# A change to a kernel

A Trainium2 kernel in raw Bass. Each change is traced through the code before it is run; then its result is given, and at the end why.

## The inputs

From the reference program:

~~~python
D_MODEL = 1024
BATCH = 1
SEQ = 256
DEPTH = 1
N_HEADS = 8
HEAD_DIM = 64
ATTN_WIDTH = N_HEADS * HEAD_DIM
MOBA_BLOCK = 256
MOBA_TOPK = 3
MOBA_Q_CHUNK = 64
POOL_WINDOWS = (2, 4, 8, 16)
POOL_GROUPS = len(POOL_WINDOWS)
POOL_WIDTH = D_MODEL // 2
POOL_GROUP_WIDTH = POOL_WIDTH // POOL_GROUPS
N_BRANCHES = 2
IN_WIDTH = 3 * ATTN_WIDTH + POOL_WIDTH + N_BRANCHES * D_MODEL
REL_BUCKETS = 32
REL_MAX_DIST = 128
N_EXPERT_GROUPS = 4
EXPERTS_PER_GROUP = 8
N_EXPERTS = N_EXPERT_GROUPS * EXPERTS_PER_GROUP
EXPERT_TOPK = 2
D_EXPERT = D_MODEL // 2
N_MOD = 6
EPS = 1e-6
NEG_INF = -1e30
DEPTH_2 = 2
HGRN_WIDTH = D_MODEL // 4
HGRN_HEADS = HGRN_WIDTH // HEAD_DIM
HGRN_CHUNK = 64
FOURIER_WIDTH = D_MODEL // 4
FOURIER_GROUPS = FOURIER_WIDTH // HEAD_DIM
ATTN_WIDTH_2 = D_MODEL // 2
ATTN_HEADS = ATTN_WIDTH_2 // HEAD_DIM
MIX_WIDTH = HGRN_WIDTH + FOURIER_WIDTH + ATTN_WIDTH_2
DILATED_PATTERNS = ((128, 1), (512, 4), (2048, 16))
ROPE_THETA = 10000.0
D_FF = 4 * D_MODEL
def setup_inputs(seed=0):
    out = dict(first_inputs(seed))
    for name, value in second_inputs(seed + 1).items():
        if name != "x":
            out[name + "_2"] = value
    return out
def setup_inputs(seed=0):
    import zlib
    import numpy as np
    out = dict(_drawn_inputs(seed))
    spreads = {}
    factors = {'norm1_g': 3.507,
     'b_gate': 8.0,
     'rel_bias': 2.692,
     'b_router_group': 8.0,
     'b_router_expert': 6.841,
     'attn_norm_w_2': 3.903,
     'hgrn_lower_bounds_2': 4.699,
     'final_norm_w_2': 2.698}
    for name, (base, spread) in spreads.items():
        noise = np.random.default_rng([zlib.crc32(name.encode()), seed]).standard_normal(out[name].shape)
        drawn = base * np.exp(spread * noise) if base else spread * noise
        out[name] = jnp.asarray(drawn.astype(out[name].dtype))
    for name, factor in factors.items():
        out[name] = (out[name] * factor).astype(out[name].dtype)
    return out
~~~

## The kernel

This version passes the check below. Parts that the changes do not touch are left out, as marked.

~~~python
import concourse.bass as bass
import concourse.mybir as mybir
import numpy as np
from concourse.alu_op_type import AluOpType as ALU
F32 = mybir.dt.float32
I32 = mybir.dt.int32
ACT = mybir.ActivationFunctionType
AX = mybir.AxisListType
P = 128
D = 1024
S = 256
KC = D // P
ST = S // P
HEADS, DH = 8, 64
EPS = 1e-6
# ... lines 16 to 19 left out
NE = GROUPS * PER_GROUP
# ... lines 21 to 53 left out
def constants():
# ... lines 55 to 75 left out
    count = (dist <= 64) * 1 + (dist % 4 == 0) * 1 + (dist % 16 == 0) * 1
# ... lines 77 to 119 left out
PAIRS = NE // 2
RX = 4
def slots():
    slot, use, before, last, uses = [], [], [], {}, {}
    for t in range(N_TILES):
        n = (t - T_EXP) % (R + RX) if T_EXP <= t < T_LAYERS else t % R
        slot.append(n)
        use.append(uses.get(n, 0))
        before.append(last.get(n, -1))
        uses[n], last[n] = use[-1] + 1, t
    return slot, use, before
# ... lines 131 to 139 stand in the diff
        "ex_in ex_out decay pair_half_0 pair_half_1 far_out at_ready at_sum placed o_square o_scaled hg_ready rot_a rot_ready "
        "score_max score_exp prob_ready hid_ready").split()
class Count:
    def __init__(self, sem):
        self.sem, self.n = sem, 0
    def up(self, ins):
        ins.then_inc(self.sem, 1)
        self.n += 1
        return ins
# ... lines 149 to 151 left out
class G:
    def __init__(self, nc, ctx, dram, out):
        self.nc, self.dram, self.out = nc, dram, out
        sem = lambda n: ctx.enter_context(nc.semaphore(n))
        self.s = {n: sem(n) for n in SEMS}
        self.slot_filled = [sem(f"slot_filled_{i}") for i in range(R + RX)]
        self.bank_full = [sem(f"bank_full_{i}") for i in range(8)]
        self.bank_free = [sem(f"bank_free_{i}") for i in range(8)]
        self.step = Count(self.s["dve_step"])
        self.at = {}
        self.fills = [0] * 8
        self.turn = 0
# ... lines 164 to 173 left out
        self.small = fix("small", 64)
# ... lines 175 to 180 left out
        self.bank = [ctx.enter_context(nc.psum_tensor(f"bank{i}", [P, 512], F32)) for i in range(8)]
# ... lines 182 to 189 left out
    def p(self, name, a=0, n=None):
        lo, hi = PRM[name]
        return self.prm[:, lo + a:(lo + a + n) if n is not None else hi]
    def c(self, name, a=0, n=None):
        lo, hi = CST[name]
        if name == "hmask":
            return self.pool_a[:, a:a + n]
        return self.cst[:, lo + a:(lo + a + n) if n is not None else hi]
    def take(self, e, key, n=None):
        if n is None:
            n = self.cycle[self.turn % len(self.cycle)]
            self.turn += 1
        u = self.at[key] = Use(n, self.fills[n], self.bank[n][:, :])
        self.idle(e, n)
        self.fills[n] += 1
        return u
# ... lines 206 to 208 left out
    def full(self, e, *key):
        u = self.at[key]
        e.wait_ge(self.bank_full[u.n], u.use + 1)
        return u.ap
    def read(self, key, ins):
        return ins.then_inc(self.bank_free[self.at[key].n], 1)
    def evac(self, e, *key):
        u = self.at[key]
        e.wait_ge(self.bank_free[u.n], u.use + 1)
    def last(self, u, ins):
        return ins.then_inc(self.bank_full[u.n], 1)
# ... lines 220 to 222 left out
    def hand_back(self, ins):
        if self.owed:
            ins.then_inc(self.s["slots_freed"], 1)
            self.owed -= 1
        return ins
    def after(self, e):
        if self.step.n:
            e.wait_ge(self.step.sem, self.step.n)
# ... lines 231 to 233 left out
        self.add, self.causal, self.out, self.pbuf, self.ptbuf = add, causal, out, pbuf, ptbuf
        self.qk_ready, self.v_ready, self.first_score = qk_ready, v_ready, first_score
    def keys(self, qt):
        return (qt + 1) * P if self.causal else S
    def pieces(self):
        return [(kt, qt) for kt in range(ST) for qt in range(ST) if not (self.causal and kt > qt)]
# ... lines 240 to 245 stand in the diff
    v_off = g.top
    v = g.area("v1", 4 * S)
    g.q3, g.k3 = (t[:, :].rearrange("p (c t) -> p c t", c=4) for t in (q, k))
    g.v3, g.u3 = (t[:, :].rearrange("p (s f) -> p s f", s=ST) for t in (v, u))
# ... lines 250 to 256 left out
    g.rs, g.scr = g.area("rs1", S)[:, :], g.area("scr1", S)[:, :]
    mod_off = g.top
    g.mod = g.area("mod", 48)
    g.spread = g.gate[:, 3328:3328 + KC * 32].rearrange("p (k r) -> p k r", k=KC)
    g.cact, g.sc1, g.sc2 = (g.area(n, KC) for n in ("cact", "sc1", "sc2"))
# ... lines 262 to 264 left out
    g.sq = g.gate[:, 0:KC * S].rearrange("p (k t) -> p k t", k=KC)
    g.top = k_off
    W = NE + 2
# ... lines 268 to 271 left out
    rank, comb2 = g.area("rank", ST * W), g.area("comb2", ST * W)
    g.rank, g.comb = (a[:, :].rearrange("p (s e) -> p s e", s=ST) for a in (rank, comb2))
# ... lines 274 to 279 left out
    g.x_s, g.a_s, g.act = g.area("x_s", KC * 2 * SLOTS), g.area("a_s", EC * 2 * SLOTS), g.area("act", DE)
# ... lines 281 to 289 left out
    g.h_tok = g.h_t[:, :].rearrange("p (s d) -> p s d", s=ST)
# ... lines 291 to 303 left out
    g.xw = g.m_all[:, 0:KC * S].rearrange("p (k t) -> p k t", k=KC)
# ... lines 305 to 310 left out
    g.D = [near[:, (4 + 2 * dr) * S:(6 + 2 * dr) * S] for dr in range(2)]
# ... lines 312 to 343 left out
def slot_free(sp, g, t):
# ... lines 345 to 353 left out
    elif T_EXP <= old < T_LAYERS:
        n = old - T_EXP
        sp.wait_ge(g.s["col_b" if n % 2 else "col_a"], n // 2 + 1)
    else:
        sp.wait_ge(g.s["slots_freed"], len(OTHER_TILES) + old - T_LAYERS + 1)
def sp_program(sp, g):
# ... lines 360 to 365 left out
    sp.wait_ge(g.s["most_known"], 1)
# ... lines 367 to 378 left out
SQUARES = {0: 0, 1: 8, 2: 16, 3: 32, 4: 36, 5: 44, 6: 48}
RECIPS = {0: 1, 1: 2, 2: 4, 3: 5, 4: 6, 5: 7, 6: 8}
ROOTS = {0: 1, 1: 2, 2: 4, 3: 6, 4: 7, 5: 9, 6: 10}
def pe_norm(e, g, n, sq, per=1):
    u = g.take(e, ("ss", n))
    for k in range(KC):
        e.wait_ge(g.s["squares"], SQUARES[n] + k // per + 1)
        ins = e.matmul(u.ap[:, 0:S], g.c("ones"), sq[:, k, :], start=k == 0, stop=k == KC - 1)
        if k < KC - 1:
            g.hand_back(ins)
    g.last(u, ins)
ADDED = {3: 1, 4: 2, 5: 3}
def pe_norm_added(e, g, n):
    u = g.take(e, ("ss", n))
    e.wait_ge(g.s["sq_added"], ADDED[n])
    last = 0 if n == 4 else 1
    for k in range(last + 1):
        ins = e.matmul(u.ap[:, 0:S], g.c("ones"), g.sq2[:, k, :], start=k == 0, stop=k == last)
    g.last(u, ins)
def pe_norm_two(e, g):
    u = g.take(e, ("ss", 2))
    for n, sq in enumerate((g.sq2, g.sq3)):
        for k in range(KC):
            e.wait_ge(g.s["squares"], SQUARES[2] + 2 * k + n + 1)
            ins = e.matmul(u.ap[:, n * S:(n + 1) * S], g.c("ones"), sq[:, k, :], start=k == 0, stop=k == KC - 1)
# ... lines 404 to 411 stand in the diff
        if k < kc - 1:
            g.hand_back(ins)
    g.last(u, ins)
def pe_tokens(e, g, key, w, acts, ready):
    for tt in range(ST):
        u = g.take(e, (*key, tt))
        for k in range(KC):
            ready(k)
            ins = e.matmul(u.ap[:, 0:256], acts[:, k, tt * P:(tt + 1) * P], w[:, k * 256:(k + 1) * 256], start=k == 0, stop=k == KC - 1)
            if k < KC - 1:
                g.hand_back(ins)
        g.last(u, ins)
# ... lines 424 to 438 left out
def pe_mix(e, g, A, c):
# ... lines 440 to 442 left out
    for j in range(2):
# ... lines 444 to 446 left out
        ins = e.matmul(u.ap[lo:lo + DH, S - w:S], A.v[:, 1, hd * DH:(hd + 1) * DH], pt[:, S:S + w], start=False, stop=True)
        if j == 0:
            ins.then_inc(g.s["mix_half"], 1)
# ... lines 450 to 457 left out
def pe_ada_rows(e, g, i):
    w = g.filled(e, ada_tile(FRONT[i]))
    u = g.take(e, ("rows", i), 6 + i % 2)
# ... lines 461 to 467 left out
    g.last(u, ins)
def pe_ada_quarters(e, g, i):
    u = g.take(e, ("ada", FRONT[i]), 6 + i % 2)
# ... lines 471 to 478 stand in the diff
def pe_first(e, g, A):
    for n in ("prm_in", "cst_in"):
        e.wait_ge(g.s[n], 16)
    g.cycle, g.turn = range(6), 0
    pe_norm(e, g, 0, g.sq)
    qk = {}
    def part(j, ks):
        w = g.filled(e, in_tile(j))
        for jj in range(2):
            if ks[0] == 0:
                qk[j, jj] = g.take(e, ("qk", 2 * j + jj))
            u = qk[j, jj]
            for k in ks:
                h_ready(e, g, 0, k)
                ins = e.matmul(u.ap[:, 0:S], w[:, k * 256 + jj * P:k * 256 + (jj + 1) * P], g.h[:, k, :], start=k == 0, stop=k == KC - 1)
# ... lines 494 to 525 left out
    g.cycle, g.turn = range(8), 6
    ready = lambda k: h_ready(e, g, 0, k)
# ... lines 528 to 531 left out
    for j in range(4):
# ... lines 533 to 535 left out
        if j:
            pe_ada_step(e, g, 7 + j)
    pe_attention_step(e, g, A, 0)
    for j in range(8):
        w = g.filled(e, in_tile(8 + j))
        for jj in range(2):
            pe_chunk(e, g, ("gate", 2 * j + jj), w, jj, 256, KC, g.h, ready)
        g.owed += 1
        pe_ada_step(e, g, 11 + j)
        pe_attention_step(e, g, A, j + 1)
    for gr in range(4):
        u = g.take(e, ("dif", gr))
        g.evac(e, "vu", 3, 1)
        e.wait_ge(g.s["pool_in"], 16)
        for tt in range(ST):
            o = (gr * ST + tt) * S
# ... lines 552 to 557 stand in the diff
        g.last(u, e.matmul(u.ap[:, 0:S], g.p("pool_w", gr * P, P), g.pbuf[gr], start=True, stop=True))
    for j in range(2):
        w = g.filled(e, branch_tile(j))
        for jj in range(4):
            pe_chunk(e, g, ("attn", 4 * j + jj), w, jj, 512, 4, g.att, lambda k: g.evac(e, "a", "m", k))
        g.owed += 1
        if j:
            pe_ada_step(e, g, 20)
    for j in range(2):
        w = g.filled(e, branch_tile(2 + j))
        for jj in range(4):
            pe_chunk(e, g, ("pool", 4 * j + jj), w, jj, 512, 4, g.pol, lambda k: g.evac(e, "pol", k))
        g.owed += 1
        if not j:
            pe_ada_step(e, g, 21)
# ... lines 573 to 606 stand in the diff
    for k in range(KC):
        for tt in range(ST):
            ins = e.matmul(g.bank[bank + k // 4][:, (k % 4) * P:(k % 4 + 1) * P], g.h_tok[:, tt, k * P:(k + 1) * P],
                           g.pick[:, tt * P:(tt + 1) * P], start=tt == 0, stop=tt == 1)
        if k % 4 == 3:
            ins.then_inc(g.s["gathered"], 1)
def pe_columns(e, g, tile, bank, blocks, stat, first, last):
    pair = [g.filled(e, tile + ex) for ex in range(2)]
    for m in range(blocks):
        for ex in range(2):
            ins = e.matmul(g.bank[bank][ex * SLOTS:(ex + 1) * SLOTS, :], stat(m)[:, ex * SLOTS:(ex + 1) * SLOTS],
                           pair[ex][:, m * 512:(m + 1) * 512], start=first and m == 0, stop=last and m == blocks - 1)
            if m == blocks - 1:
                ins.then_inc(g.s["col_b" if ex else "col_a"], 1)
def pe_scatter(e, g, p):
    gy, put = g.gy[p % 2], g.put[p % 2]
    for oc in range(KC):
        ins = e.matmul(g.bank[4 + oc // 2][:, (oc % 2) * S:(oc % 2 + 1) * S], gy[:, oc * P:(oc + 1) * P], put[:, :],
                       start=p == oc % 2 == 0, stop=False, skip_group_check=True)
    ins.then_inc(g.s["scattered"], 1)
def pe_experts(e, g):
# ... lines 628 to 632 left out
        g.idle(e, n)
    e.wait_ge(s["pick_ready"], 1)
    pe_gather(e, g, 0)
    for n in range(2, 4):
# ... lines 637 to 644 stand in the diff
            pe_columns(e, g, tile + 4 + 2 * half, b + 1, 4, lambda m: g.x_s[:, (4 * half + m) * P:(4 * half + m + 1) * P], half == 0, half == 1)
        if p:
            e.wait_ge(s["gy_act"], p)
            e.wait_ge(s["gy_dve"], p)
            pe_scatter(e, g, p - 1)
        e.wait_ge(s["act_ready"], p + 1)
        for f in range(EC):
            ins = e.transpose(g.bank[b][:, f * P:(f + 1) * P], g.act[:, f * P:(f + 1) * P], g.c("ident"))
        ins.then_inc(s["act_turned"], 1)
        e.wait_ge(s["pickw_ready"], p + 1)
        for tt in range(ST):
            ins = e.transpose(g.bank[b + 1][:, tt * P:(tt + 1) * P], g.pickw[:, tt * P:(tt + 1) * P], g.c("ident"))
        ins.then_inc(s["put_turned"], 1)
        if p < PAIRS - 1:
            e.wait_ge(s["pick_ready"], p + 2)
# ... lines 660 to 664 left out
    e.wait_ge(s["gy_act"], PAIRS)
    e.wait_ge(s["gy_dve"], PAIRS)
    pe_scatter(e, g, PAIRS - 1)
def pe_over(e, g):
    s = g.s
    e.wait_ge(s["most_known"], 1)
    most = e.value_load(g.most[0:1, 0:1])
    with e.If(most > CAP):
        e.wait_ge(s["scattered"], PAIRS)
        e.sem_inc(s["over_done"], 1)
        for n in range(4):
            for j in range(4):
# ... lines 677 to 683 stand in the diff
                ins = e.matmul(g.bank[0][:, tt * P:(tt + 1) * P], g.c("ones"), g.over_dg[:, tt * P:(tt + 1) * P], start=True, stop=True)
            ins.then_inc(s["over_cb"], 1)
            e.wait_ge(s["over_filled"], i * 96 + 96)
            e.wait_ge(s["over_cbs"], i + 1)
            for fc in range(EC):
                if fc >= 2:
                    e.wait_ge(s["over_a"], i * 4 + (fc - 1))
                for which in range(2):
                    b = g.bank[(fc % 2) * 2 + which]
# ... lines 693 to 703 left out
def pe_layer(e, g, l):
    s = g.s
    n = 2 + 2 * l
    ready = lambda k: h_ready(e, g, n, k)
    raw = lambda which: lambda k: e.wait_ge(s["xw"], KC * (2 * l + which) + k + 1)
    def project(tile, oc):
        w = g.filled(e, layer_tile(l, tile))
        for jj in range(2):
# ... lines 712 to 719 left out
        for jj in range(2):
# ... lines 721 to 743 left out
        for tt in range(ST):
# ... lines 745 to 751 left out
        ins = e.matmul(u.ap[:, c * S:(c + 1) * S], g.c("headones"), g.tmp4[:, c, :], start=True, stop=True)
# ... lines 753 to 758 left out
        for tt in range(ST):
# ... lines 760 to 764 left out
    g.cycle, g.turn = range(4), 0
# ... lines 766 to 781 left out
    g.cycle, g.turn = range(8), 0
    for j in range(4):
        w = g.filled(e, layer_tile(l, 12 + j))
        for jj in range(2):
# ... lines 786 to 795 left out
        for jj in range(2):
# ... lines 797 to 804 left out
    for oc in range(KC):
        u = g.take(e, ("down", l, oc))
        for half in range(2):
# ... lines 808 to 816 left out
def pe_hgrn(e, g, l, dr, c):
    if c == 0:
        e.wait_ge(g.s["decay"], 16 * (2 * l + dr + 1))
        kt, qt = (0, 1) if dr == 0 else (1, 0)
        us = [g.take(e, ("far", l, dr, j)) for j in range(2)]
# ... lines 822 to 834 left out
    for tt in range(ST):
        us = [g.take(e, ("lv", l, dr, c, tt, j)) for j in range(2)]
# ... lines 837 to 851 left out
def pe_hgrn_out(e, g, l):
# ... lines 853 to 858 left out
    for c in range(2):
        u = g.take(e, ("o", l, c))
        for tt in range(ST):
            for far in range(2):
                for j in range(2):
# ... lines 864 to 871 left out
                    if tt == far == 1 and j == 0:
                        ins.then_inc(g.s["o_half"], 1)
# ... lines 874 to 880 left out
        ins = e.matmul(u.ap[:, (n % 2) * S:(n % 2 + 1) * S], g.c("perm"), src[:, n % 4, :], start=True, stop=True)
        if n % 2 == 1:
            g.last(u, ins)
def pe_layer_scores(e, g, l, c):
    us = [g.take(e, ("s", l, 2 * c + j)) for j in range(2)]
# ... lines 886 to 903 left out
def pe_layer_mix(e, g, l, c):
# ... lines 905 to 908 left out
    for kt in range(ST):
        for j in range(2):
# ... lines 911 to 913 left out
            if kt == 1 and j == 0:
                ins.then_inc(g.s["mix_half"], 1)
# ... lines 916 to 920 left out
    for jj in range(2):
# ... lines 922 to 935 left out
    g.turn = 0
# ... lines 937 to 939 left out
def act_norm(e, g, n, x, ready, sq, rs, scr):
    for k in range(KC):
        ready(k)
        e.activation(sq[:, k, :], x[:, k, :], ACT.Square).then_inc(g.s["squares"], 1)
    act_root(e, g, n, rs, scr)
def act_root(e, g, n, rs, scr):
    e.wait_ge(g.s["recip"], RECIPS[n])
    e.activation(rs, scr, ACT.Sqrt).then_inc(g.s["root"], 1)
def act_shift(e, g, n, shift, ready=lambda k: None):
    for k in range(KC):
        ready(k)
        e.wait_ge(g.s["h_scaled"], KC * n + k + 1)
        e.activation(g.h[:, k, :], g.h[:, k, :], ACT.Identity, bias=shift[:, k:k + 1]).then_inc(g.s["h_shifted"], 1)
def act_attention_step(e, g, A, c):
    if c < 4:
        for s in range(4 * c, 4 * c + 4):
            pr = A.pbuf[s % 8][:, 0:A.keys(s % 2)]
            e.wait_ge(g.s["row_max"], A.base + s + 1)
            e.activation(pr, pr, ACT.Exp, bias=g.small[:, 2 * s:2 * s + 1], accum_out=g.small[:, 2 * s + 1:2 * s + 2]).then_inc(g.s["row_exp"], 1)
# ... lines 959 to 965 left out
    if 2 <= c <= 5:
        ps = g.full(e, A.name, "m", c - 2)
        e.wait_ge(g.s["mix_half"], A.base // 4 + c - 1)
        g.read((A.name, "m", c - 2), e.copy(A.out[:, c - 2, :], ps[:, 0:S]))
def act_first(e, g, A):
# ... lines 971 to 973 left out
    e.dma_start(g.posi[:, :], g.dram["pos"].to_broadcast([P, S])).then_inc(s["pos_in"], 16)
    e.dma_start(g.cst[:, 0:early], g.dram["cst"][:, 0:early]).then_inc(s["cst_in"], 16)
    e.dma_start(g.tab[0:BUCKETS, :], g.dram["tab"][0:BUCKETS, :]).then_inc(s["tab_in"], 16)
    e.dma_start(g.tab_neg[0:HEADS, :], g.dram["tab"][BUCKETS:BUCKETS + 1, :].to_broadcast([HEADS, NB_ROW])).then_inc(s["tab_in"], 16)
# ... lines 978 to 980 left out
    for k in range(KC):
        e.wait_ge(s["x_in"], 16)
        e.activation(g.sq[:, k, :], g.x[:, k, :], ACT.Square).then_inc(s["squares"], 1)
# ... lines 984 to 991 left out
    for oc in range(8):
        ps = g.full(e, "qk", oc)
        g.read(("qk", oc), e.copy((g.q3 if oc < 4 else g.k3)[:, oc % 4, :], ps[:, 0:S]))
    e0 = g.small[:, 52:60]
# ... lines 996 to 999 left out
    for j in range(8):
        for oc in (2 * j, 2 * j + 1):
            ps = g.full(e, "gate", oc)
            g.read(("gate", oc), e.activation(g.gate3[:, oc, :], ps[:, 0:S], ACT.Sigmoid, bias=g.p("b_gate", oc, 1)))
        act_attention_step(e, g, A, j + 1)
    for gr in range(4):
        ps = g.full(e, "dif", gr)
        g.read(("dif", gr), e.copy(g.pbuf[gr], ps[:, 0:S]))
# ... lines 1008 to 1019 stand in the diff
            e.wait_ge(s[n], 6 * p + 2)
        if p:
            e.wait_ge(s["act_turned"], p)
        e.activation(g.act[:, :], g.bank[b][:, :], ACT.Silu).then_inc(s["silu_done"], 1)
        e.wait_ge(s["act_turned"], p + 1)
# ... lines 1025 to 1033 stand in the diff
def act_over(e, g):
    s = g.s
    e.wait_ge(s["most_known"], 1)
    most = e.value_load(g.most[0:1, 0:1])
# ... lines 1038 to 1044 stand in the diff
            for fc in range(EC):
                e.wait_ge(s["over_gate"], i * 4 + (fc + 1))
                e.activation(g.over_act[:, fc, :], g.bank[(fc % 2) * 2][:, 0:S], ACT.Silu).then_inc(s["over_silu"], 1)
def act_layer(e, g, l):
    s = g.s
    if l == 0:
        for k in range(KC):
            e.wait_ge(s["x_moe"], k + 1)
            e.activation(g.sq2[:, k, :], g.x[:, k, :], ACT.Square).then_inc(s["squares"], 1)
            e.activation(g.sq3[:, k, :], g.x[:, k, :], ACT.Square, scale=g.p("gf", k, 1)).then_inc(s["squares"], 1)
        e.wait_ge(s["recip"], 3)
        e.activation(g.r1, g.inv1, ACT.Sqrt).then_inc(s["root"], 1)
        act_root(e, g, 2, g.rs2, g.scr2)
    else:
        act_norm(e, g, 4, g.x, lambda k: g.evac(e, "down", 0, k), g.sq2, g.rs2, g.scr2)
    def evict(oc):
        ps = g.full(e, "in", l, oc)[:, 0:S]
# ... lines 1062 to 1065 left out
        elif oc < 10:
            if l == 0 and oc == 8:
                e.wait_ge(s["x_out"], KC)
# ... lines 1069 to 1072 left out
        for tt in range(ST):
# ... lines 1074 to 1087 left out
    for oc in range(10, 14):
# ... lines 1089 to 1094 left out
    for oc in (2, 3):
# ... lines 1096 to 1101 left out
    D = g.D[1].rearrange("p (h s x) -> p h s x", h=4, s=ST)
    for b in range(2):
        rows = slice(HB * b, HB * b + HB)
        e.copy(AT[rows, :, :, b, :], D[rows]).then_inc(s["placed"], 1)
    tokens(1)
    o, inv = g.sg[:, 0:2, :], g.sg[:, 2:4, :]
    for c in range(2):
        ps = g.full(e, "o", l, c)[:, 0:S]
        e.wait_ge(g.s["o_half"], 2 * l + c + 1)
        g.read(("o", l, c), e.copy(o[:, c, :], ps))
        g.evac(e, "o", l, c)
        e.activation(g.tmp4[:, c, :], o[:, c, :], ACT.Square).then_inc(s["o_square"], 1)
    for c in range(2):
        for tt in range(ST):
# ... lines 1116 to 1120 left out
    e.activation(inv, g.tmp4[:, 2:4, :], ACT.Sqrt).then_inc(s["root"], 1)
    tokens(2)
    for c in range(2):
        ps = g.full(e, "four", l, c)[:, 0:S]
# ... lines 1125 to 1137 left out
    for j in range(4):
        g.evac(e, "lout", l, j)
        e.activation(g.sq2[:, 2 * j:2 * j + 2, :], g.x[:, 2 * j:2 * j + 2, :], ACT.Square).then_inc(s["squares"], 1)
    act_root(e, g, 3 + 2 * l, g.rs2, g.scr2)
    for oc in range(4, 32):
        ps = g.full(e, "up", l, oc)[:, 0:S]
        g.read(("up", l, oc), e.activation(g.hid[:, oc, :], ps, ACT.Relu))
def act_layer_exp(e, g, l, c):
    for h in (2 * c, 2 * c + 1):
        m, total = g.small[:, 4 * h:4 * h + 2], g.small[:, 4 * h + 2:4 * h + 4]
        e.wait_ge(g.s["score_max"], 8 * l + h + 1)
        for qt in range(ST):
            pr = g.prob[h % 4][:, qt * S:(qt + 1) * S]
            e.activation(pr, pr, ACT.Exp, bias=m[:, qt:qt + 1], accum_out=total[:, qt:qt + 1]).then_inc(g.s["score_exp"], 1)
def act_layer_turn(e, g, l, c):
    for h in (2 * c, 2 * c + 1):
        ps = g.full(e, "t", l, h)
        if h >= 4:
            g.full(e, "m", l, c - 2)
            e.wait_ge(g.s["mix_half"], 4 * (l + 1) + c - 1)
        g.read(("t", l, h), e.copy(g.prob_t[h % 4], ps))
def act_layer_mix(e, g, l, c):
    ps = g.full(e, "m", l, c)
    e.wait_ge(g.s["mix_half"], 4 * (l + 1) + c + 1)
    g.read(("m", l, c), e.copy(g.mix[:, 4 + c, :], ps[:, 0:S]))
# ... lines 1163 to 1167 left out
def act_far(e, g, l, dr):
    AT = g.AT.rearrange("p (c j) (s b x) -> p j c s b x", j=2, s=ST, b=2)
    rows = slice(HB * dr, HB * dr + HB)
    for j in range(2):
        ps = g.full(e, "far", l, dr, j)
        e.copy(g.AL[:, (4 * dr + 2 * j) * P:(4 * dr + 2 * j + 2) * P], ps[:, 0:2 * P]).then_inc(g.s["far_out"], 1)
        g.read(("far", l, dr, j), e.copy(AT[rows, j, :, :, 1 - dr, :], ps[rows, S:2 * S].rearrange("p (c s x) -> p c s x", c=2, s=ST)))
# ... lines 1175 to 1186 stand in the diff
    act_experts(e, g)
    act_over(e, g)
    for l in range(DEPTH2):
        act_layer(e, g, l)
    act_norm(e, g, 6, g.x, lambda k: g.evac(e, "down", 1, k), g.sq2, g.rs2, g.scr2)
    for n in range(2):
        cols = slice(n * 4 * S, (n + 1) * 4 * S)
        e.wait_ge(g.s["h_scaled"], KC * 6 + 4 * n + 4)
        e.dma_start(g.out[:, cols], g.h_t[:, cols]).then_inc(g.s["result_out"], 16)
    e.wait_ge(g.s["result_out"], 32)
def dve_inv(e, g, key, ps, scr, n, scaled, done):
    ins = e.tensor_scalar(scr, ps, 1.0 / n, EPS, ALU.mult, ALU.add)
    g.read(key, ins)
    g.evac(e, *key)
    e.reciprocal(scr, scr).then_inc(g.s[done], 1)
def dve_norm(e, g, n, scale, h, rs, scr):
    ps = g.full(e, "ss", n)
    dve_inv(e, g, ("ss", n), ps[:, 0:S], scr, D, None, "recip")
def dve_scale(e, g, n, scale, h, rs, roots):
    e.wait_ge(g.s["root"], roots)
    for k in range(KC):
        e.scalar_tensor_tensor(out=h[:, k, :], in0=g.x[:, k, :], scalar=scale[:, k:k + 1], in1=rs, op0=ALU.mult,
                               op1=ALU.mult).then_inc(g.s["h_scaled"], 1)
# ... lines 1210 to 1236 left out
        ins = e.scalar_tensor_tensor(out=o, in0=w[:, k * 256:(k + 1) * 256], scalar=g.cact[:, k:k + 1], in1=o, op0=ALU.mult, op1=ALU.add)
# ... lines 1238 to 1240 left out
def dve_ada_rows(e, g, i):
    ps = g.full(e, "rows", i)
# ... lines 1243 to 1247 left out
    e.sem_inc(g.s["ada_acc"], 1)
def dve_ada_bias(e, g, n):
    ps = g.full(e, "ada", n)
    g.read(("ada", n), e.tensor_tensor(g.mod[:, 2 * n:2 * n + 2], ps[:, 0:2], g.p("b_ada", 2 * n, 2), ALU.add))
def dve_first(e, g, A):
    s, step = g.s, g.step
    dve_angles(e, g)
    e.wait_ge(s["cact_ready"], 1)
    e.tensor_copy(g.spread, g.cact[:, :].unsqueeze(2).to_broadcast([P, KC, 32])).then_inc(s["cact_spread"], 1)
# ... lines 1257 to 1259 left out
    for m in range(4):
# ... lines 1261 to 1266 left out
        step.up(e.scalar_tensor_tensor(out=g.sc1[:, two], in0=g.mod[:, 8 + 2 * m:10 + 2 * m], scalar=1.0, in1=g.p("g1", 2 * m, 2),
                                       op0=ALU.add, op1=ALU.mult))
        g.after(e)
        e.wait_ge(s["root"], 1)
        for k in (2 * m, 2 * m + 1):
            e.scalar_tensor_tensor(out=g.h[:, k, :], in0=g.x[:, k, :], scalar=g.sc1[:, k:k + 1], in1=g.rs, op0=ALU.mult,
                                   op1=ALU.mult).then_inc(s["h_scaled"], 1)
    e.wait_ge(s["tab_in"], 48)
    dve_ada(e, g, 8)
    ps = g.full(e, "row")
    g.read(("row",), e.tensor_tensor(g.row[0:HEADS, :], ps[0:HEADS, 0:NB_ROW], g.tab_neg[0:HEADS, :], ALU.add))
    for j in range(4):
        if j:
            dve_ada(e, g, 8 + j)
        for tt in range(ST):
            ps = g.full(e, "vu", j, tt)
            g.read(("vu", j, tt), e.tensor_copy((g.v3 if j < 2 else g.u3)[:, tt, (j % 2) * 256:(j % 2 + 1) * 256], ps[:, 0:256]))
# ... lines 1284 to 1286 left out
    for j in range(8):
        dve_ada(e, g, 12 + j)
        dve_ada_bias(e, g, 11 + j)
        if j < 3:
# ... lines 1291 to 1302 stand in the diff
        if oc == 7:
            dve_ada_bias(e, g, 20)
    for oc in range(KC):
        if oc == 4:
            dve_ada_bias(e, g, 21)
        ps = g.full(e, "pool", oc)
        g.read(("pool", oc), e.tensor_tensor(g.gate3[:, 8 + oc, :], g.gate3[:, 8 + oc, :], ps[:, 0:S], ALU.mult))
# ... lines 1310 to 1329 stand in the diff
    ki = g.posi[:, :]
    two_pi = 2 * np.pi
    c1 = 6.28125
    c2 = 0.0019350051879882812
    c3 = two_pi - c1 - c2
    pi = float(np.nextafter(np.float32(np.pi), np.float32(0)))
    def d(ins):
        step.up(ins)
        g.after(e)
# ... lines 1339 to 1353 left out
def dve_bounds_first(e, g):
    s, step = g.s, g.step
# ... lines 1356 to 1362 left out
def dve_bounds(e, g):
    s, step = g.s, g.step
# ... lines 1365 to 1379 left out
def dve_route(e, g):
    s, step, rt = g.s, g.step, g.rt
# ... lines 1382 to 1384 left out
    bc = lambda a, n: a.unsqueeze(2).to_broadcast([P, ST, n])
# ... lines 1386 to 1388 left out
    fis = stat[10:12]
    sel, one, tmp, comb = rt["sel"], rt["one"], rt["tmp"], rt["comb"]
    def d(ins):
        step.up(ins)
# ... lines 1393 to 1399 stand in the diff
    first4 = g.c("first4").unsqueeze(1).to_broadcast([P, ST, GROUPS])
    first32 = g.c("first32").unsqueeze(1).to_broadcast([P, ST, NE])
    d(e.tensor_reduce(m, zg, AX.X, ALU.max))
    e.tensor_tensor(g3, zg, bc(m, GROUPS), ALU.subtract).then_inc(s["route_exp_in"], 1)
# ... lines 1404 to 1408 left out
    oh4 = goh3.unsqueeze(3).to_broadcast([P, ST, GROUPS, PER_GROUP])
# ... lines 1410 to 1418 left out
    e.tensor_tensor(rt["picked"][:, :], one[:, :], tmp[:, :], ALU.max).then_inc(s["picked"], 1)
    e.tensor_tensor(df, tops[1], tops[0], ALU.subtract).then_inc(s["route_exp_in"], 1)
    e.wait_ge(s["route_exp_out"], 1)
    d(e.tensor_reduce(total, g3, AX.X, ALU.add))
    d(e.reciprocal(pg, total))
    e.wait_ge(s["picked"], 1)
    ps = g.full(e, "rank")
    g.read(("rank",), e.scalar_tensor_tensor(out=g.rank[:, :, 0:NE], in0=ps[:, 0:2 * NE].rearrange("p (s e) -> p s e", s=ST), scalar=1.0,
                                             in1=v3(rt["picked"]), op0=ALU.add, op1=ALU.mult))
    g.evac(e, "rank")
    dve_picks(e, g, 0, g.pick, False, "pick_ready")
    e.wait_ge(s["route_exp_out"], 2)
# ... lines 1431 to 1439 left out
    ps = g.full(e, "count")
    g.read(("count",), e.tensor_reduce(g.cnt_f[:, :], ps[:, 0:NE], AX.X, ALU.max))
    g.evac(e, "count")
    e.tensor_copy(g.most[:, :], g.cnt_f[:, :]).then_inc(s["most_known"], 1)
    d(e.tensor_scalar(g.over, g.rank[:, :, 0:NE], float(CAP + 1), None, ALU.is_ge))
    d(e.tensor_tensor(g.over, g.over, v3(comb), ALU.mult))
def dve_picks(e, g, p, dst, weighted, done):
    for tt in range(ST):
        for j in range(2):
            o, ex = dst[:, (2 * tt + j) * SLOTS:(2 * tt + j + 1) * SLOTS], 2 * p + j
            if weighted:
                ins = e.tensor_scalar(o, g.iota, g.rank[:, tt, ex:ex + 1], g.comb[:, tt, ex:ex + 1], ALU.is_equal, ALU.mult)
# ... lines 1452 to 1461 stand in the diff
        if p:
            e.wait_ge(s["put_turned"], p)
        dve_picks(e, g, p, g.pickw, True, "pickw_ready")
        for n in ("col_a", "col_b"):
            e.wait_ge(s[n], 6 * p + 4)
# ... lines 1467 to 1474 stand in the diff
            e.wait_ge(s[n], 6 * p + 6)
        e.tensor_copy(g.gy[p % 2][:, 512:1024], g.bank[b + 1][:, :]).then_inc(s["gy_dve"], 1)
def dve_over(e, g):
# ... lines 1478 to 1484 stand in the diff
                e.tensor_scalar(g.over_dg[:, tt * P:(tt + 1) * P], g.c("ident"), g.over[:, tt, bass.ds(i, 1)], None,
                                ALU.mult).then_inc(s["over_diag"], 1)
            e.wait_ge(s["over_cbs"], i + 1)
            for fc in range(EC):
# ... lines 1489 to 1491 left out
                e.tensor_tensor(a, a, g.bank[(fc % 2) * 2 + 1][:, 0:S], ALU.mult).then_inc(s["over_mul"], 1)
# ... lines 1493 to 1495 left out
def dve_rs_scaled(e, g, n):
    e.wait_ge(g.s["root"], ROOTS[n])
    e.wait_ge(g.s["xw"], KC * (n - 1))
    for k in range(KC):
        e.tensor_tensor(g.h[:, k, :], g.xw[:, k, :], g.rs2, ALU.mult).then_inc(g.s["h_scaled"], 1)
def dve_norm_two(e, g):
    ps = g.full(e, "ss", 2)
    g.step.up(e.tensor_scalar(g.inv1, ps[:, 0:S], 1.0 / D, EPS, ALU.mult, ALU.add))
    g.after(e)
    e.reciprocal(g.inv1, g.inv1).then_inc(g.s["recip"], 1)
    e.wait_ge(g.s["recip"], 3)
    ins = e.scalar_tensor_tensor(out=g.inv12, in0=ps[:, S:2 * S], scalar=1.0 / D, in1=g.inv1, op0=ALU.mult, op1=ALU.mult)
# ... lines 1508 to 1513 left out
    e.tensor_tensor(g.scr2, g.inv12, g.inv1, ALU.mult).then_inc(g.s["recip"], 1)
def dve_add_squares(e, g, n, j, per):
    e.wait_ge(g.s["squares"], SQUARES[n] + j + 1)
# ... lines 1517 to 1519 left out
    ins = e.tensor_tensor(to, to, g.sq2[:, j * per:(j + 1) * per, :], ALU.add)
# ... lines 1521 to 1524 left out
def dve_layer(e, g, l):
    s, step = g.s, g.step
# ... lines 1527 to 1534 left out
    e.wait_ge(s["root"], ROOTS[n])
# ... lines 1536 to 1538 left out
        ps = g.full(e, "in", l, 4 + c)
# ... lines 1540 to 1558 left out
    if l == 0:
        for k in range(KC):
            e.scalar_tensor_tensor(out=g.x[:, k, :], in0=g.x[:, k, :], scalar=g.p("gf", k, 1), in1=g.r1, op0=ALU.mult,
                                   op1=ALU.mult).then_inc(s["x_out"], 1)
    dve_pairs(e, g, l, 1)
    e.wait_ge(s["at_ready"], 16 * (l + 1))
    e.tensor_tensor(g.D[1], g.D[0], g.D[1], ALU.add).then_inc(s["at_sum"], 1)
# ... lines 1566 to 1569 left out
        ps = g.full(e, "rot", l, i)
# ... lines 1571 to 1580 left out
    ps = g.full(e, "os", l)[:, 0:2 * S].rearrange("p (c t) -> p c t", c=2)
# ... lines 1582 to 1584 left out
    e.wait_ge(s["root"], 5 + 3 * l)
# ... lines 1586 to 1594 left out
    for j in range(4):
        ps = g.full(e, "lout", l, j)
        xs = g.x[:, 2 * j:2 * j + 2, :]
        if l == 0 and j == 0:
            e.wait_ge(s["x_out"], KC)
        g.read(("lout", l, j), e.tensor_tensor(xs, xs, ps.rearrange("p (c t) -> p c t", c=2), ALU.add))
        g.evac(e, "lout", l, j)
        for k in (2 * j, 2 * j + 1):
            e.tensor_scalar(g.xw[:, k, :], g.x[:, k, :], scale2[:, k:k + 1], None, ALU.mult).then_inc(s["xw"], 1)
# ... lines 1604 to 1608 left out
    for oc in range(4):
        ps = g.full(e, "up", l, oc)
        g.read(("up", l, oc), e.tensor_tensor(g.hid[:, oc, :], ps[:, 0:S], g.rs2, ALU.mult))
    for oc in range(4):
# ... lines 1613 to 1615 left out
    for oc in range(4, 32):
        g.evac(e, "up", l, oc)
        e.tensor_tensor(g.hid[:, oc, :], g.hid[:, oc, :], g.hid[:, oc, :], ALU.mult).then_inc(s["hid_ready"], 1)
    for oc in range(KC):
        ps = g.full(e, "down", l, oc)
        g.read(("down", l, oc), e.tensor_tensor(g.x[:, oc, :], g.x[:, oc, :], ps[:, 0:S], ALU.add))
        if l == 0:
            g.evac(e, "down", l, oc)
            w1 = PRM["layer"][0] + 16 + oc
            e.tensor_scalar(g.xw[:, oc, :], g.x[:, oc, :], g.prm[:, w1:w1 + 1], None, ALU.mult).then_inc(s["xw"], 1)
# ... lines 1626 to 1636 left out
    ps = g.full(e, "s", l, h)
# ... lines 1638 to 1647 left out
        ins = e.tensor_scalar(pr, pr, total[:, qt:qt + 1], None, ALU.mult)
# ... lines 1649 to 1692 left out
        for tt in range(ST):
# ... lines 1694 to 1704 left out
def dve_program(e, g):
# ... lines 1706 to 1710 left out
    e.wait_ge(g.s["scattered"], PAIRS)
    for k in range(KC + 1):
        if k < KC:
            ps = g.bank[4 + k // 2][:, (k % 2) * S:(k % 2 + 1) * S]
            e.scalar_tensor_tensor(out=g.x[:, k, :], in0=ps, scalar=g.mod[:, 40 + k:41 + k], in1=g.x[:, k, :], op0=ALU.mult,
                                   op1=ALU.add).then_inc(g.s["x_moe"], 1)
        if k:
            e.wait_ge(g.s["x_moe"], k)
            e.tensor_scalar(g.xw[:, k - 1, :], g.x[:, k - 1, :], g.gfw[:, k - 1:k], None, ALU.mult).then_inc(g.s["xw"], 1)
# ... lines 1720 to 1723 left out
def pool_program(e, g):
# ... lines 1725 to 1728 left out
    for qt in range(ST):
# ... lines 1730 to 1732 left out
        e.dma_start(g.bias[:, o:o + HEADS * nk].rearrange("p (h k) -> p h k", h=HEADS), src).then_inc(s["bias_in"], 16)
# ... lines 1734 to 1756 left out
def kernel(**inputs):
# ... lines 1758 to 1777 left out
    for l in range(DEPTH2):
        w = a["w_in_2"][l]
        W = 256
# ... lines 1781 to 1819 left out
~~~

## The check

Each version is built for the chip and then run in the instruction-level simulator with its race detector on. The run must end, and the outputs must be finite and agree with the reference within bounds. A version can fail by a data race, a semaphore race, a deadlock, NaN or inf, wrong values, a read of memory that it has not written, or a refusal by the build. The simulator fills memory that was never written with NaN and refuses most reads of bytes that still belong to an earlier tile.

## Change 1, to the kernel above

~~~diff
--- before.py
+++ after.py
@@ -131,9 +131,9 @@
 SLOT, USE, BEFORE = slots()
 SEMS = ("x_in prm_in cst_in late_in tab_in pos_in pool_in row_out bias_in mask_in slots_in result_out slots_freed ada_freed "
         "cact_ready cact_spread ada_rows ada_acc squares sq_added recip root h_scaled h_shifted trig_ready rope_ready lb_diff lb_exp lb_step "
-        "dve_step route_exp_in route_exp_out picked most_known x_moe xw x_out "
+        "dve_step shift_spread rms_ready route_exp_in route_exp_out picked most_known x_moe xw x_out "
         "row_max row_exp prob mixed1 "
-        "mix_half o_half col_a col_b pick_ready pickw_ready gathered x_act x_dve gy_act gy_dve "
+        "mix_half o_half col_a col_b pick_ready pickw_ready gathered x_dve gy_act gy_dve "
         "silu_done act_ready act_turned a_copied put_turned put_ready scattered "
         "over_ready over_filled over_diag over_cb over_cbs over_gate over_up over_silu over_mul over_a over_done over_h "
         "sig_ready forget log_in log_f keys cum_ready "
@@ -240,6 +240,9 @@
 def memory(g):
     g.top = g.base
     g.bias = g.area("bias", HEADS * 384)
+    g.xs = g.bias[:, 0:KC * S].rearrange("p (k t) -> p k t", k=KC)
+    g.shift_spread = g.bias[:, KC * S:KC * S + KC * P].rearrange("p (k t) -> p k t", k=KC)
+    g.zb, g.rms = g.small[:, 0:36], g.small[:, 40:40 + ST]
     q = g.area("q1", 4 * S)
     k_off = g.top
     k, u = (g.area(n, 4 * S) for n in ("k1", "u1"))
@@ -404,8 +407,8 @@
     g.last(u, ins)
 def h_ready(e, g, n, k):
     e.wait_ge(g.s["h_shifted" if n < 2 else "h_scaled"], KC * n + k + 1)
-def pe_chunk(e, g, key, w, j, width, kc, acts, ready):
-    u = g.take(e, key)
+def pe_chunk(e, g, key, w, j, width, kc, acts, ready, bank=None):
+    u = g.take(e, key, bank)
     for k in range(kc):
         ready(k)
         ins = e.matmul(u.ap[:, 0:S], w[:, k * width + j * P:k * width + (j + 1) * P], acts[:, k, :], start=k == 0, stop=k == kc - 1)
@@ -471,8 +474,8 @@
     e.wait_ge(g.s["ada_acc"], i + 1)
     e.matmul(u.ap[:, 0:1], g.acc[i % 2][:, 0:P], g.c("every32"), start=True, stop=True).then_inc(g.s["ada_freed"], 1)
     g.last(u, e.matmul(u.ap[:, 1:2], g.acc[i % 2][:, P:2 * P], g.c("every32"), start=True, stop=True))
-def pe_ada_step(e, g, n):
-    u = g.take(e, ("ada", n))
+def pe_ada_step(e, g, n, bank=None):
+    u = g.take(e, ("ada", n), bank)
     e.wait_ge(g.s["ada_acc"], n + 1)
     e.matmul(u.ap[:, 0:1], g.acc[n % 2][:, 0:P], g.c("ones", 0, 1), start=True, stop=True).then_inc(g.s["ada_freed"], 1)
     g.last(u, e.matmul(u.ap[:, 1:2], g.acc[n % 2][:, P:2 * P], g.c("ones", 0, 1), start=True, stop=True))
@@ -552,6 +555,11 @@
             ins = e.matmul(u.ap[:, 0:S], g.u3[:, tt, gr * P:(gr + 1) * P], g.pool_a[:, o:o + S], start=tt == 0, stop=tt == ST - 1)
         g.last(u, ins)
     pe_ada_step(e, g, 19)
+    u = g.take(e, ("zb",))
+    e.wait_ge(g.s["shift_spread"], 1)
+    for k in range(KC):
+        ins = e.matmul(u.ap[:, 0:36], g.shift_spread[:, k, :], g.p("w_router", k * 36, 36), start=k == 0, stop=k == KC - 1)
+    g.last(u, ins)
     for gr in range(4):
         u = g.take(e, ("pol", gr))
         g.evac(e, "dif", gr)
@@ -573,34 +581,54 @@
     for j in range(4):
         w = g.filled(e, branch_tile(4 + j))
         for jj in range(2):
-            pe_chunk(e, g, ("out", 2 * j + jj), w, jj, 256, KC, g.h, lambda k: e.wait_ge(g.s["mixed1"], k + 1))
+            pe_chunk(e, g, ("out", 2 * j + jj), w, jj, 256, KC, g.h, lambda k: e.wait_ge(g.s["mixed1"], k + 1), (2 * j + jj) % 4)
         g.owed += 1
         if j in (1, 2):
-            pe_ada_step(e, g, 21 + j)
-    pe_norm(e, g, 1, g.sq)
+            pe_ada_step(e, g, 21 + j, 6)
 def pe_route(e, g):
-    us = [g.take(e, ("z", tt), tt) for tt in range(ST)]
-    for k in range(KC):
-        h_ready(e, g, 1, k)
+    zs = [g.take(e, ("z", tt), 4 + tt) for tt in range(ST)]
+    ss = g.take(e, ("ss", 1), 6)
+    def logits(k):
+        e.wait_ge(g.s["h_scaled"], KC + k + 1)
         for tt in range(ST):
-            ins = e.matmul(us[tt].ap[:, 0:36], g.h[:, k, tt * P:(tt + 1) * P], g.p("w_router", k * 36, 36), start=k == 0, stop=k == KC - 1)
+            ins = e.matmul(zs[tt].ap[:, 0:36], g.xs[:, k, tt * P:(tt + 1) * P], g.p("w_router", k * 36, 36), start=k == 0, stop=k == KC - 1)
             if k == KC - 1:
-                g.last(us[tt], ins)
-    for n in (2, 3, 0, 1):
-        u = g.take(e, ("h_tok", n), n)
+                g.last(zs[tt], ins)
+    def squares(k):
+        e.wait_ge(g.s["squares"], SQUARES[1] + k + 1)
+        for tt in range(ST):
+            ins = e.matmul(ss.ap[:, tt:tt + 1], g.sq[:, k, tt * P:(tt + 1) * P], g.c("ones", 0, 1), start=k == tt == 0, stop=k == KC - 1,
+                           skip_group_check=True)
+            if k < KC - 1:
+                g.hand_back(ins)
+        if k == KC - 1:
+            g.last(ss, ins)
+    def turn(n, bank):
+        u = g.take(e, ("h_tok", n), bank)
         for j in range(4):
             k, tt = 4 * (n % 2) + j, n // 2
-            ins = e.transpose(u.ap[:, j * P:(j + 1) * P], g.h[:, k, tt * P:(tt + 1) * P], g.c("ident"))
+            e.wait_ge(g.s["h_scaled"], KC + k + 1)
+            ins = e.transpose(u.ap[:, j * P:(j + 1) * P], g.xs[:, k, tt * P:(tt + 1) * P], g.c("ident"))
         g.last(u, ins)
+    turn(0, 7)
+    for k in range(6):
+        logits(k)
+        squares(k)
+    turn(2, 0)
+    for k in (6, 7):
+        squares(k)
+        logits(k)
+    turn(1, 1)
+    turn(3, 2)
     tri, ones = g.slot_cst[:, 0:P], g.c("ones")
     p3 = g.rt["picked"][:, :].rearrange("p (s e) -> p s e", s=ST)
-    u = g.take(e, ("rank",), 2)
+    u = g.take(e, ("rank",), 4)
     e.wait_ge(g.s["slots_in"], 16)
     e.wait_ge(g.s["picked"], 1)
     e.matmul(u.ap[:, 0:NE], tri, p3[:, 0, :], start=True, stop=True)
     e.matmul(u.ap[:, NE:2 * NE], ones, p3[:, 0, :], start=True, stop=False)
     g.last(u, e.matmul(u.ap[:, NE:2 * NE], tri, p3[:, 1, :], start=False, stop=True))
-    u = g.take(e, ("count",), 3)
+    u = g.take(e, ("count",), 5)
     e.matmul(u.ap[:, 0:NE], ones, p3[:, 0, :], start=True, stop=False)
     g.last(u, e.matmul(u.ap[:, 0:NE], ones, p3[:, 1, :], start=False, stop=True))
 def pe_gather(e, g, bank):
@@ -637,8 +665,7 @@
         g.idle(e, n)
     for p in range(PAIRS):
         tile, b = T_EXP + 12 * p, 2 * (p % 2)
-        e.wait_ge(s["x_act"], p + 1)
-        e.wait_ge(s["x_dve"], p + 1)
+        e.wait_ge(s["x_dve"], 2 * p + 2)
         for half in range(2):
             pe_columns(e, g, tile + 2 * half, b, 4, lambda m: g.x_s[:, (4 * half + m) * P:(4 * half + m + 1) * P], half == 0, half == 1)
         for half in range(2):
@@ -677,7 +704,7 @@
                 k, tt = 2 * n + j // 2, j % 2
                 ins = e.transpose(g.bank[n][:, j * P:(j + 1) * P], g.h_tok[:, tt, k * P:(k + 1) * P], g.c("ident"))
             ins.then_inc(s["over_ready"], 1)
-        e.wait_ge(s["over_h"], 4)
+        e.wait_ge(s["over_h"], KC)
         with e.Fori(0, NE) as i:
             e.wait_ge(s["over_diag"], i * 2 + 2)
             for tt in range(ST):
@@ -1008,12 +1035,12 @@
     for gr in range(4):
         ps = g.full(e, "pol", gr)
         g.read(("pol", gr), e.mul(g.pol[:, gr, :], ps[:, 0:S], g.p("pool_scale", gr, 1)))
-    act_norm(e, g, 1, g.x, lambda k: g.evac(e, "out", k), g.sq, g.rs, g.scr)
-    act_shift(e, g, 1, g.mod[:, 24:32])
+    for k in range(KC):
+        g.evac(e, "out", k)
+        e.activation(g.sq[:, k, :], g.x[:, k, :], ACT.Square).then_inc(s["squares"], 1)
+    act_root(e, g, 1, g.rms, g.rms)
 def act_experts(e, g):
     s = g.s
-    e.wait_ge(s["gathered"], 1)
-    e.copy(g.x_s[:, 0:512], g.bank[0][:, :]).then_inc(s["x_act"], 1)
     for p in range(PAIRS):
         b = 2 * (p % 2)
         for n in ("col_a", "col_b"):
@@ -1025,9 +1052,6 @@
         e.copy(g.a_s[:, :], g.bank[b][:, :]).then_inc(s["a_copied"], 1)
         e.wait_ge(s["put_turned"], p + 1)
         e.copy(g.put[p % 2][:, :], g.bank[b + 1][:, 0:S]).then_inc(s["put_ready"], 1)
-        if p < PAIRS - 1:
-            e.wait_ge(s["gathered"], 2 * p + 3)
-            e.copy(g.x_s[:, 0:512], g.bank[2 - b][:, :]).then_inc(s["x_act"], 1)
         for n in ("col_a", "col_b"):
             e.wait_ge(s[n], 6 * p + 5)
         e.copy(g.gy[p % 2][:, 0:512], g.bank[b][:, :]).then_inc(s["gy_act"], 1)
@@ -1038,7 +1062,8 @@
     with e.If(most > CAP):
         for n in range(4):
             e.wait_ge(s["over_ready"], 4)
-            e.copy(g.h[:, 2 * n:2 * n + 2, :].rearrange("p k t -> p (k t)"), g.bank[n][:, :]).then_inc(s["over_h"], 1)
+            for k in (2 * n, 2 * n + 1):
+                e.activation(g.h[:, k, :], g.bank[n][:, (k % 2) * S:(k % 2 + 1) * S], ACT.Identity, bias=g.mod[:, 24 + k:25 + k]).then_inc(s["over_h"], 1)
         with e.Fori(0, NE) as i:
             e.wait_ge(s["over_cb"], i + 1)
             e.copy(g.over_cbs, g.bank[0][:, 0:S]).then_inc(s["over_cbs"], 1)
@@ -1175,12 +1200,13 @@
 def act_program(e, g):
     A = first_attention(g)
     act_first(e, g, A)
+    e.wait_ge(g.s["rms_ready"], 1)
+    for n in (0, 2, 1, 3):
+        ps = g.full(e, "h_tok", n)
+        tt = n // 2
+        g.read(("h_tok", n), e.activation(g.h_tok[:, tt, (n % 2) * 512:(n % 2 + 1) * 512], ps, ACT.Identity, scale=g.rms[:, tt:tt + 1]))
     e.wait_ge(g.s["route_exp_in"], 1)
     e.activation(g.rt_g[:, :], g.rt_g[:, :], ACT.Exp).then_inc(g.s["route_exp_out"], 1)
-    for n in (2, 3, 0, 1):
-        g.full(e, "h_tok", 1)
-        ps = g.full(e, "h_tok", n)
-        g.read(("h_tok", n), e.copy(g.h_tok[:, n // 2, (n % 2) * 512:(n % 2 + 1) * 512], ps))
     df = g.rt_m[:, 5 * ST:6 * ST]
     e.wait_ge(g.s["route_exp_in"], 2)
     e.activation(df, df, ACT.Exp).then_inc(g.s["route_exp_out"], 1)
@@ -1291,12 +1317,16 @@
             dve_scores(e, g, A, j + 1)
         if j == 4:
             dve_bounds(e, g)
+    g.evac(e, "ada", 15)
+    e.tensor_copy(g.shift_spread, g.mod[:, 24:32].unsqueeze(2).to_broadcast([P, KC, P])).then_inc(s["shift_spread"], 1)
     mixed = g.h
     g.evac(e, "gate", 15)
     for oc in range(KC):
         if oc % 4 == 0:
             if oc == 0:
                 dve_ada_bias(e, g, 19)
+                ps = g.full(e, "zb")
+                g.read(("zb",), e.tensor_tensor(g.zb, ps[:, 0:36], g.p("b_router"), ALU.add))
             dve_ada(e, g, 20 + oc // 4)
         ps = g.full(e, "attn", oc)
         g.read(("attn", oc), e.tensor_tensor(mixed[:, oc, :], g.gate3[:, oc, :], ps[:, 0:S], ALU.mult))
@@ -1310,20 +1340,25 @@
         g.evac(e, "pool", oc)
         g.evac(e, "attn", oc)
         e.tensor_tensor(mixed[:, oc, :], mixed[:, oc, :], g.gate3[:, 8 + oc, :], ALU.add).then_inc(s["mixed1"], 1)
-    g.evac(e, "ada", 15)
+    g.evac(e, "ada", 19)
+    step.up(e.scalar_tensor_tensor(out=g.sc2[:, :], in0=g.mod[:, 32:40], scalar=1.0, in1=g.p("g2"), op0=ALU.add, op1=ALU.mult))
+    sc2_done = step.n
     for oc in range(KC):
         if oc in (0, 2):
             dve_ada(e, g, 22 + oc // 2)
         ps = g.full(e, "out", oc)
         g.read(("out", oc), e.scalar_tensor_tensor(out=g.x[:, oc, :], in0=ps[:, 0:S], scalar=g.mod[:, 16 + oc:17 + oc], in1=g.x[:, oc, :],
                                                    op0=ALU.mult, op1=ALU.add))
+        if oc == 0:
+            e.wait_ge(step.sem, sc2_done)
+        g.evac(e, "out", oc)
+        e.tensor_scalar(g.xs[:, oc, :], g.x[:, oc, :], g.sc2[:, oc:oc + 1], None, ALU.mult).then_inc(s["h_scaled"], 1)
         if oc in (3, 5):
             dve_ada_bias(e, g, 21 + oc // 2)
-    g.evac(e, "ada", 19)
-    step.up(e.scalar_tensor_tensor(out=g.sc2[:, :], in0=g.mod[:, 32:40], scalar=1.0, in1=g.p("g2"), op0=ALU.add, op1=ALU.mult))
-    dve_norm(e, g, 1, None, g.h, g.rs, g.scr)
-    g.after(e)
-    dve_scale(e, g, 1, g.sc2, g.h, g.rs, 2)
+    ps = g.full(e, "ss", 1)
+    g.read(("ss", 1), e.tensor_scalar(g.rms, ps[:, 0:ST], 1.0 / D, EPS, ALU.mult, ALU.add).then_inc(s["recip"], 1))
+    e.wait_ge(s["root"], 2)
+    e.reciprocal(g.rms, g.rms).then_inc(s["rms_ready"], 1)
 def dve_angles(e, g):
     s, step = g.s, g.step
     ang, kf, r, r2 = g.pbuf[0:4]
@@ -1393,7 +1428,9 @@
         g.after(e)
     for tt in range(ST):
         ps = g.full(e, "z", tt)
-        g.read(("z", tt), e.tensor_tensor(z[:, tt, :], ps[:, 0:36], g.p("b_router"), ALU.add))
+        if tt == 0:
+            e.wait_ge(s["rms_ready"], 1)
+        g.read(("z", tt), e.scalar_tensor_tensor(out=z[:, tt, :], in0=ps[:, 0:36], scalar=g.rms[:, tt:tt + 1], in1=g.zb, op0=ALU.mult, op1=ALU.add))
     for tt in range(ST):
         g.evac(e, "z", tt)
     zg = z[:, :, 0:GROUPS]
@@ -1452,10 +1489,15 @@
             else:
                 ins = e.tensor_scalar(o, g.iota, g.rank[:, tt, ex:ex + 1], None, ALU.is_equal)
     ins.then_inc(g.s[done], 1)
+def dve_slots_in(e, g, p, bank):
+    for half in range(2):
+        e.wait_ge(g.s["gathered"], 2 * p + half + 1)
+        e.tensor_tensor(g.x_s[:, 512 * half:512 * half + 512].rearrange("p (k t) -> p k t", k=4),
+                        g.bank[bank + half][:, :].rearrange("p (k t) -> p k t", k=4),
+                        g.mod[:, 24 + 4 * half:28 + 4 * half].unsqueeze(2).to_broadcast([P, 4, P]), ALU.add).then_inc(g.s["x_dve"], 1)
 def dve_experts(e, g):
     s = g.s
-    e.wait_ge(s["gathered"], 2)
-    e.tensor_copy(g.x_s[:, 512:1024], g.bank[1][:, :]).then_inc(s["x_dve"], 1)
+    dve_slots_in(e, g, 0, 0)
     dve_picks(e, g, 1, g.pick, False, "pick_ready")
     for p in range(PAIRS):
         b = 2 * (p % 2)
@@ -1467,8 +1509,7 @@
         e.wait_ge(s["silu_done"], p + 1)
         e.tensor_tensor(g.act[:, :], g.act[:, :], g.bank[b + 1][:, :], ALU.mult).then_inc(s["act_ready"], 1)
         if p < PAIRS - 1:
-            e.wait_ge(s["gathered"], 2 * p + 4)
-            e.tensor_copy(g.x_s[:, 512:1024], g.bank[3 - b][:, :]).then_inc(s["x_dve"], 1)
+            dve_slots_in(e, g, p + 1, 2 - b)
         if p < PAIRS - 2:
             dve_picks(e, g, p + 2, g.pick, False, "pick_ready")
         for n in ("col_a", "col_b"):
@@ -1478,7 +1519,7 @@
     s = g.s
     most = e.value_load(g.most[0:1, 0:1])
     with e.If(most > CAP):
-        e.wait_ge(s["over_h"], 4)
+        e.wait_ge(s["over_h"], KC)
         with e.Fori(0, NE) as i:
             e.wait_ge(s["over_done"], i + 1)
             for tt in range(ST):
~~~

### Trace

1. The hunks in order.
 - SEMS adds `shift_spread` and `rms_ready`, and drops `x_act`.
 - `memory` lays `xs` on bias columns 0:2048 and `shift_spread` on 2048:3072, with `zb` and `rms` on small 0:36 and 40:42.
 - `pe_chunk` and `pe_ada_step` take an optional bank.
 - PE gains a `zb` product, puts `out` in banks 0-3 and ada 22/23 in bank 6.
 - `pe_route` is rebuilt: z in banks 4/5, ss in 6, h_tok in 7/0/1/2, rank in 4, count in 5.
 - `pe_experts` waits on `x_dve` alone; `over_h` now counts to KC.
 - ACT loses `act_shift` 1 and its x_s copies. It roots `rms`, scales h_tok before the first exp, and adds the shift in `act_over`.
 - DVE gains the spread, zb, xs and rms, the scaled z, and `dve_slots_in`.

2. Algebra. The old h is x·rs·sc2 + shift. Now xs = x·sc2, the logits are (xs·W)·rms + (shift·W + b), and h_tok is xsᵀ·rms without the shift. The shift returns in `dve_slots_in` for columns 24+4·half..27+4·half, and in `act_over` as `bias=g.mod[:, 24 + k:25 + k]`. There k=2n, 2n+1 reads bank n halves 0 and 1, matching the over transposes. One-hot picks commute with the row scale. An empty slot column now holds the shift rather than zero, but its put row is zero, so it contributes nothing. Values agree.

3. Do xs and shift_spread fit, and are the old bytes dead? 2048 + 8·128 = 3072 = 8·384, exactly the area. Bias is consumed by `dve_scores`, last issued at j=2 in the DVE loop; the spread is written after j=7, behind `g.evac(e, "ada", 15)`, a wait on an increment that DVE issues later than those reads. How `dve_scores` reads it is left out. The routing areas restart at `k_off`, beyond bias and q1. No printed line places another live tensor there.

4. Is `small` free for zb? Attention uses columns 2s and 2s+1, s to 15, so 0..31; e0 holds 52:60. ACT's last Exp is in step 3, and DVE passes `gate` 15 before zb. rms at 40:42 meets none of the printed ranges.

5. zb ordering. PE issues dif, ada 19, zb, pol; zb waits `shift_spread` 1, which DVE raises before any attn read. DVE's `full("zb")` follows ada_bias 19, in PE's order, so no cycle appears. Is zb ordered before z reads it on the same engine? The VectorE page of the Trainium skill warns that consecutive DVE ops do not make a read-after-write safe. zb carries a bank_free increment. In the eight-bank rotation four pol and four attn uses follow, so attn 3 takes zb's bank, and `g.evac(e, "attn", oc)` at oc=3 waits on a higher count. That covers zb.

6. mod. `g.evac(e, "ada", 15)` stands before the spread, and biases to 18 are already issued. sc2 follows evac 19; its consumer at oc=0 waits `sc2_done`. These close.

7. The out loop. Chunks 0..7 sit in banks 0,1,2,3,0,1,2,3; chunk 4 waits for out 0's read. Ada 22 follows out 3 and ada 23 follows out 5 on PE; DVE biases them after oc 3 and 5. Bank 6 for ada 23 needs ada 22's read, which does not need ada 23. ss in bank 6 waits for 23. DVE updates x, waits evac out, then writes xs and raises h_scaled from 8 to 16. Layer norm 2 still starts at KC·2 = 16, and nothing later uses `h_shifted`.

8. The ss group. `start=k == tt == 0` clears bank 6 once. tt=1 at k=0 finds a clear bit and overwrites; later k accumulate. The PSUM page of the Trainium skill describes this idiom: one `first_mm` in a bank with disjoint columns. Squares waits run 9..16, as SQUARES[1]=8 asks. Hand-backs stay at seven possible, k=0..6.

9. rms chain. DVE writes rms, `recip` reaches 2 = RECIPS[1]; ACT roots it, root 2; DVE inverts after `root` 2 and raises `rms_ready`; ACT and DVE route both wait 1. The instruction carries two increments, `.then_inc(s["recip"],1)` and then `g.read`. Does the builder accept two? Printed code elsewhere keeps one per instruction, for instance `if k < KC - 1: g.hand_back(ins)` before `g.last`. No printed line states a limit, and the Trainium skill does not say. It stays an open risk, not a finding.

10. h_tok shares memory with g.h, which `out` reads as mixed. ACT writes h_tok only after rms_ready, which follows ss being full, hence after all earlier PE matmuls; the TensorE page says matmuls complete in program order. Transposes now read xs, so the dropped wait on h_tok 1 guarded a hazard that is gone.

11. Does gather see h_tok n=3, in bank 2? The opening waits of `pe_experts` are left out. ACT now copies all four before the first exp, DVE waits `route_exp_out` 1 before picks, and PE waits `pick_ready` 1. ACT is strict FIFO, so the chain covers all four. Gather into banks 2/3 follows `g.idle`.

12. Bank reuse. Rank in 4 and count in 5 wait, through take, for the z reads. Scatter into 4-7 begins at p=1 after gy_act and gy_dve, long after the bank 6 and 7 reads.

13. Experts. p=0: x_dve reaches 2 and PE waits 2; middle p=7 waits 16; p=15 waits 32. `dve_slots_in(p+1, 2-b)` waits gathered 2p+3 and 2p+4. PE's gather for p+1 needs act_ready p+1 and pick_ready p+2, both raised earlier by DVE, so no cycle. x_s overwriting follows the col waits at 6p+4, after all four x_s column passes.

14. over_h is raised eight times and both waiters ask KC=8. Operands have at most one PSUM tensor, and start partitions are 0.

15. Forecast: the moved reads all close, and a pass is likelier than not. The riskiest new access is the h_tok write over mixed, closed by `rms_ready`. The main doubt is the two increments on the rms instruction, which could lead to a build refusal.

Verdict before the run: it passes the check (chance of passing: 62 in 100).

### Result

The version was refused by the build.

~~~text
AssertionError: I-8180: 2 semaphore updates (recip, bank_free_6) on one instruction; bass accepts 1. The compiler would reject bank_free_6. Put bank_free_6 on a later instruction.
  line 1788, in _: dve_program(e, g)
  line 1748, in dve_program: dve_first(e, g, A)
  line 1359, in dve_first: g.read(("ss", 1), e.tensor_scalar(g.rms, ps[:, 0:ST], 1.0 / D, EPS, ALU.mult, ALU.add).then_inc(s["recip"], 1))
  line 214, in read: return ins.then_inc(self.bank_free[self.at[key].n], 1)
~~~

## Trying a fix

Step 9 of the trace left this open. The `tensor_scalar` that writes `g.rms` takes `recip` by its own `then_inc` and `bank_free_6` inside `g.read`, because `ss` 1 was moved to bank 6; one instruction accepts one. A repair must keep both counts and raise `recip` only once `rms` has landed.

~~~diff
--- before.py
+++ after.py
@@ -1357,5 +1357,7 @@
             dve_ada_bias(e, g, 21 + oc // 2)
     ps = g.full(e, "ss", 1)
-    g.read(("ss", 1), e.tensor_scalar(g.rms, ps[:, 0:ST], 1.0 / D, EPS, ALU.mult, ALU.add).then_inc(s["recip"], 1))
+    g.read(("ss", 1), e.tensor_scalar(g.rms, ps[:, 0:ST], 1.0 / D, EPS, ALU.mult, ALU.add))
+    g.evac(e, "ss", 1)
+    e.sem_inc(s["recip"], 1)
     e.wait_ge(s["root"], 2)
     e.reciprocal(g.rms, g.rms).then_inc(s["rms_ready"], 1)
~~~

The instruction keeps only `bank_free_6`. `g.evac` waits for that completion, and `e.sem_inc`, already used on this engine for `ada_acc`, then brings `recip` to 2, so ACT roots a finished `rms` and later `RECIPS` hold. No other changed line shows two increments. No cycle is added, since the wait needs only the instruction before it. What remains is a fault hidden by the refusal: a left-out user of `small` or of the bias area. Chance of passing: 77 in 100.

The patched version passed the check.

The pass confirms that one update per instruction was the refusal's fault and that no second fault lay behind it in this check; the patched version was not run on a chip. The patch cures the fault: the `tensor_scalar` carries only `bank_free_6`, and `rms` has landed before `recip` rises. It gives up nothing visible, since DVE next waits for `root` 2 anyway. Moving `ss` 1 to bank 6 gives the message its name `bank_free_6`; in any bank `g.read` would add a second update. No other printed place needs mending.

## Why change 1 failed

The rule, that bass accepts one semaphore update per instruction, comes from the message. Before the change norm 1 went through `dve_inv`, which kept the two apart: `g.read(key, ins)` stood on the `tensor_scalar`, and `then_inc(g.s[done], 1)` on the `reciprocal`, after `g.evac(e, *key)`. The new line drops that helper and joins both updates on one instruction.

On a chip. The build refuses this version, so no program exists and nothing reaches a chip.

The trace in hindsight. Step 9 found the exact line and quoted both increments, then closed with "It stays an open risk, not a finding". Step 15 named "a build refusal" and still forecast a pass.

The printed code pointed more firmly to a refusal than step 9 allowed. Besides the `g.hand_back` guard that it cites, `dve_inv`, the helper that this very change replaces, splits its two increments over two instructions. `pe_mix` and `pe_layer_mix` put `mix_half` on a j == 0 matmul rather than the last. The rule itself is stated only by the message.

Step 8 also miscounts the hand-backs: `g.hand_back(ins)` stands inside the `for tt in range(ST)` loop of `squares`, so k=0..6 give fourteen possible, not seven. The failure does not turn on it, and the patched version passes with that loop as it is.

To carry over. When a change adds a `then_inc` to an instruction that is also passed through a helper such as `g.read`, `g.last` or `g.hand_back`, open the helper and count the updates on that one instruction: bass accepts one.
